# A change to a kernel

A Trainium2 kernel in Tile. Each change is traced through the code before it is run; then its result is given, and at the end why.

## The inputs

From the reference program:

~~~python
D_MODEL = 1024
BATCH = 1
SEQ = 512
DEPTH = 2
HEAD_DIM = 64
H_FOX = 8
H_SB = 8
N_HEADS = H_FOX + H_SB
MIX_WIDTH = N_HEADS * HEAD_DIM
ATTN_IN = 3 * MIX_WIDTH + H_FOX
CONV_WIDTH = D_MODEL
CONV_K = 3
FFN_CONV_K = 3
D_FF = 2816
Q_BLOCK = 128
N_ATTN = (DEPTH + 1) // 2
N_CONV = DEPTH // 2
EPS = 1e-6
kernel_name = 'fox_stickbreak_shortconv_hybrid'
_drawn_inputs = setup_inputs
def setup_inputs(seed: int = 0) -> dict:
    key = jax.random.key(seed)
    ks = jax.random.split(key, 20)
    f32 = jnp.float32
    out_scale = (2 * DEPTH) ** -0.5
    def normal(k, shape, scale):
        return scale * jax.random.normal(k, shape, f32)
    def gain(k, shape):
        return 1.0 + 0.05 * jax.random.normal(k, shape, f32)
    x = jax.random.normal(ks[0], (BATCH, SEQ, D_MODEL), f32)
    attn_norm = gain(ks[1], (N_ATTN, D_MODEL))
    attn_w_in = normal(ks[2], (N_ATTN, D_MODEL, ATTN_IN), D_MODEL ** -0.5)
    attn_f_bias = jnp.linspace(1.0, 6.0, H_FOX, dtype=f32)[None, :] + normal(ks[3], (N_ATTN, H_FOX), 0.1)
    fox_q_gain = gain(ks[4], (N_ATTN, HEAD_DIM))
    fox_k_gain = gain(ks[5], (N_ATTN, HEAD_DIM))
    sb_q_gain = gain(ks[6], (N_ATTN, HEAD_DIM))
    sb_k_gain = gain(ks[7], (N_ATTN, HEAD_DIM))
    attn_w_out = normal(ks[8], (N_ATTN, MIX_WIDTH, D_MODEL), out_scale * MIX_WIDTH ** -0.5)
    conv_norm = gain(ks[9], (N_CONV, D_MODEL))
    conv_w_in = normal(ks[10], (N_CONV, D_MODEL, 3 * CONV_WIDTH), D_MODEL ** -0.5)
    conv_kernel = normal(ks[11], (N_CONV, CONV_K, CONV_WIDTH), CONV_K ** -0.5)
    conv_w_out = normal(ks[12], (N_CONV, CONV_WIDTH, D_MODEL), out_scale * CONV_WIDTH ** -0.5)
    ffn_norm = gain(ks[13], (DEPTH, D_MODEL))
    ffn_w_up = normal(ks[14], (DEPTH, D_MODEL, 2 * D_FF), D_MODEL ** -0.5)
    ffn_conv = normal(ks[15], (DEPTH, FFN_CONV_K, 2 * D_FF), FFN_CONV_K ** -0.5)
    ffn_w_down = normal(ks[16], (DEPTH, D_FF, D_MODEL), out_scale * D_FF ** -0.5)
    return {
        'x': x,
        'attn_norm': attn_norm, 'attn_w_in': attn_w_in, 'attn_f_bias': attn_f_bias,
        'fox_q_gain': fox_q_gain, 'fox_k_gain': fox_k_gain,
        'sb_q_gain': sb_q_gain, 'sb_k_gain': sb_k_gain, 'attn_w_out': attn_w_out,
        'conv_norm': conv_norm, 'conv_w_in': conv_w_in, 'conv_kernel': conv_kernel,
        'conv_w_out': conv_w_out,
        'ffn_norm': ffn_norm, 'ffn_w_up': ffn_w_up, 'ffn_conv': ffn_conv, 'ffn_w_down': ffn_w_down,
    }
def setup_inputs(seed=0):
    import zlib
    import numpy as np
    out = dict(_drawn_inputs(seed))
    spreads = {}
    factors = {'attn_norm': 2.715,
     'fox_q_gain': 8.0,
     'fox_k_gain': 8.0,
     'sb_q_gain': 7.914,
     'sb_k_gain': 8.0,
     'ffn_norm': 2.938,
     'conv_norm': 3.864}
    for name, (base, spread) in spreads.items():
        noise = np.random.default_rng([zlib.crc32(name.encode()), seed]).standard_normal(out[name].shape)
        drawn = base * np.exp(spread * noise) if base else spread * noise
        out[name] = __import__('jax').numpy.asarray(drawn.astype(out[name].dtype))
    for name, factor in factors.items():
        out[name] = (out[name] * factor).astype(out[name].dtype)
    return out
~~~

## The kernel

This version passes the check below.

~~~python
from contextlib import ExitStack
import concourse.bass as bass
import concourse.tile as tile
from concourse import mybir
from concourse._compat import with_exitstack
from concourse.masks import make_identity
F32 = mybir.dt.float32
F32R = mybir.dt.float32r
BF16 = mybir.dt.bfloat16
I32 = mybir.dt.int32
AF = mybir.ActivationFunctionType
ALU = mybir.AluOpType
AX = mybir.AxisListType
P = 128
S = 512
NB = S // P
D = 1024
ND = D // P
DFF = 2816
NF = DFF // P
HD = 64
EPS = 1e-6
MASKED = -1.0e30
CHUNK = 1056
AHEAD = 2
PT = 2
WB = 4
PRE = 12.0
SUM_STEP = 0.6
WARM = 34
HEADS, NORM0 = 4.0, 4.6
SUMS, ROWS = 3.0, 5.0
NSUMS, NROWS = 4.0, 3.0
FILL1, FILL2 = 1.0, 2.6
@with_exitstack
def trunk(
    ctx: ExitStack,
    tc: tile.TileContext,
    x, attn_norm, attn_w_in, attn_f_bias, fox_q_gain, fox_k_gain, sb_q_gain, sb_k_gain,
    attn_w_out, conv_norm, conv_w_in, conv_kernel, conv_w_out, ffn_norm, ffn_w_up,
    ffn_conv, ffn_w_down, out,
):
    nc = tc.nc
    act, dve, pe, pool = nc.scalar, nc.vector, nc.tensor, nc.gpsimd
    const = ctx.enter_context(tc.tile_pool(name="const", bufs=1))
    wp = ctx.enter_context(tc.tile_pool(name="wp", bufs=3))
    work = ctx.enter_context(tc.tile_pool(name="work", bufs=2))
    tiny = ctx.enter_context(tc.tile_pool(name="tiny", bufs=4))
    ps = ctx.enter_context(tc.tile_pool(name="ps", bufs=3, space=bass.MemoryType.PSUM))
    n_ps = [0]
    def bank(tag):
        n_ps[0] += 1
        return ps.tile([P, S], F32, tag=tag, name=f"ps{tag}{n_ps[0]}", bufs={"a": 2, "b": 4, "c": 2}[tag])
    def f32(ap):
        return ap.bitcast(F32)
    blank = tiny.tile([P, P], BF16, tag="blank", name="blank", bufs=1)
    nc.vector.memset(blank, 0.0)
    xin_scope = ExitStack()
    xin = xin_scope.enter_context(tc.tile_pool(name="xin", bufs=1))
    x_tok = xin.tile([P, NB, D], F32, tag="x", name="x_tok")
    xr = x[0].rearrange("(b p) d -> p b d", p=P)
    first = xin.tile([8, P], F32, tag="first", name="first")
    act.dma_start(first, attn_norm[0].rearrange("(t p) -> t p", p=P))
    heads_in = xin.tile([4, P], F32, tag="heads_in", name="heads_in")
    def load_heads():
        for i, g in enumerate((fox_q_gain, fox_k_gain, sb_q_gain, sb_k_gain)):
            nc.gpsimd.dma_start(heads_in[i:i + 1, :].rearrange("o (j d) -> o j d", j=2), g[:, None, :].to_broadcast([1, 2, HD]))
    def load_x(q):
        nc.sync.dma_start(x_tok[:, :, q * 256:(q + 1) * 256], xr[:, :, q * 256:(q + 1) * 256])
    load_x(0)
    warm = tiny.tile([P, 1], F32, tag="warm", name="warm", bufs=1)
    act.activation(warm, blank[:, 0:1], AF.Copy)
    spare = wp.tile([P, CHUNK], F32, tag="raw", name="spare")
    small = spare[0:48, 0:P]
    f_bias = const.tile([P, 8], F32, tag="f_bias", name="f_bias")
    taps_in = spare[0:66, 512:1024].rearrange("p (i c) -> p i c", c=P)
    def load_small():
        q = nc.gpsimd
        q.dma_start(f_bias, attn_f_bias.to_broadcast([P, 8]))
        q.dma_start(small[0:16, :], ffn_norm.rearrange("l (t p) -> (l t) p", p=P))
        q.dma_start(small[16:24, :], conv_norm[0].rearrange("(t p) -> t p", p=P))
        q.dma_start(small[24:48, :], conv_kernel[0].rearrange("j (t p) -> (j t) p", p=P))
        for layer in range(2):
            rows = ffn_conv[layer].rearrange("j (t p) -> (j t) p", p=P)
            for half in range(2):
                q.dma_start(taps_in[:, 2 * layer + half, :], rows[66 * half:66 * (half + 1), :])
    ident = const.tile([P, P], F32, tag="ident", name="ident")
    make_identity(nc, ident)
    ident16 = const.tile([P, P], BF16, tag="ident16", name="ident16")
    make_identity(nc, ident16)
    masks = []
    for i in range(2):
        m = const.tile([P, P], BF16, tag=f"mask{i}", name=f"mask{i}")
        pool.memset(m, 0.0)
        pool.affine_select(out=m, in_=m, pattern=[[-1, P]], compare_op=ALU.is_ge, fill=MASKED, base=-i, channel_multiplier=1)
        masks.append(m)
    head_ones = const.tile([P, 2], F32, tag="head_ones", name="head_ones")
    pool.memset(head_ones, 0.0)
    pool.memset(head_ones[0:HD, 0:1], 1.0)
    pool.memset(head_ones[HD:P, 1:2], 1.0)
    ones = const.tile([P, 1], F32, tag="ones", name="ones")
    pool.memset(ones, 1.0)
    gains = const.tile([P, 48], F32, tag="gains", name="gains")
    taps = const.tile([P, 4 * 66], F32, tag="taps", name="taps")
    first_gains = const.tile([P, 8], F32, tag="first_gains", name="first_gains")
    head_gains = const.tile([P, 4], F32, tag="head_gains", name="head_gains")
    def load_gains():
        t = bank("c")
        pe.transpose(t[:, 0:48], small, ident[0:48, 0:48])
        dve.tensor_copy(gains, t[:, 0:48])
        t = bank("c")
        for i in range(4):
            pe.transpose(t[:, i * 66:(i + 1) * 66], taps_in[:, i, :], ident[0:66, 0:66])
        dve.tensor_copy(taps, t[:, 0:4 * 66])
    def load_head_gains():
        t = bank("c")
        pe.transpose(t[:, 0:4], heads_in, ident[0:4, 0:4])
        dve.tensor_copy(head_gains, t[:, 0:4])
        for i in (0, 2):
            dve.tensor_scalar(head_gains[:, i:i + 1], head_gains[:, i:i + 1], HD ** -0.5, None, op0=ALU.mult)
    def gain_of(norm, f):
        return gains[:, norm + f:norm + f + 1]
    def ffn_tap(layer, j, t):
        i = (layer * 3 + j) * 44 + t
        return taps[:, i:i + 1]
    def conv_tap(j, t):
        i = 24 + j * 8 + t
        return gains[:, i:i + 1]
    def behind(later, earlier):
        tc.add_manual_dep(
            later.ins, earlier.ins.name,
            mybir.DependencyInfo(mybir.DependencyClass.NoSync, mybir.DependencyReason.DATA), reason="order",
        )
    clock, later, fillers, quota = [0.0], [], [], [0.0]
    def spend(us):
        clock[0] += us
        while later and later[0][0] <= clock[0]:
            later.pop(0)[2]()
    def after(us, fn):
        later.append((clock[0] + us, len(later), fn))
        later.sort(key=lambda e: e[0])
    def flush():
        while later:
            later.pop(0)[2]()
    def fill(us):
        quota[0] += us
        while quota[0] > 0 and fillers:
            before = clock[0]
            if next(fillers[0], None) is None:
                fillers.pop(0)
            quota[0] -= clock[0] - before
    def run(gen):
        for _ in gen:
            pass
    wanted, ready, at, halve = [], [], [0], {}
    def want(dram, k0, nk, c0, n, *more):
        wanted.append((dram, k0, nk, (c0, n) + more))
    def load(i):
        dram, k0, nk, parts = wanted[i]
        n = sum(parts[1::2])
        raw = wp.tile([P, CHUNK], F32, tag="raw", name=f"raw{i}")
        hi = wp.tile([P, CHUNK], F32R, tag="whi", name=f"whi{i}", bufs=3)
        lo = wp.tile([P, CHUNK], F32R, tag="wlo", name=f"wlo{i}", bufs=3)
        v = raw[:, 0:nk * n].rearrange("p (k c) -> p k c", c=n)
        to = 0
        for c0, width in zip(parts[::2], parts[1::2]):
            with nc.allow_non_contiguous_dma(reason="eight columns"):
                nc.sync.dma_start(
                    v[:, :, to:to + width], dram[k0 * P:(k0 + nk) * P, c0:c0 + width].rearrange("(k p) c -> p k c", p=P))
            to += width
        def part(a, b):
            at_ = slice(a * n, b * n)
            made = act.activation(hi[:, at_], raw[:, at_], AF.Copy)
            dve.tensor_tensor(lo[:, at_], raw[:, at_], f32(hi[:, at_]), op=ALU.subtract)
            return made
        halve[i] = part, nk
        return [t[:, 0:nk * n].rearrange("p (k c) -> p k c", c=n) for t in (hi, lo)]
    def split_all(i, last=None):
        part, nk = halve.pop(i)
        made = part(0, nk)
        if last is not None:
            behind(made, last)
    def weights(ahead=AHEAD):
        while len(ready) < min(len(wanted), at[0] + 1 + ahead):
            ready.append(load(len(ready)))
            split_all(len(ready) - 1)
        at[0] += 1
        return ready[at[0] - 1]
    def mm3(acc, w, rhs, first, last):
        pe.matmul(acc, w[0], rhs[0], start=first, stop=False)
        pe.matmul(acc, w[0], rhs[1], start=False, stop=False)
        pe.matmul(acc, w[1], rhs[0], start=False, stop=last)
        spend(0.65)
    h = const.tile([P, ND, S], F32, tag="h", name="h")
    hs_hi = const.tile([P, ND, S], F32R, tag="hs_hi", name="hs_hi")
    hs_lo = const.tile([P, ND, S], F32R, tag="hs_lo", name="hs_lo")
    class Norm:
        def __init__(self, name, base):
            self.name, self.base = name, base
            self.row, self.held = None, []
            self.acc = work.tile([P, S], F32, tag="y", name=f"nacc_{name}") if name != "n0" else None
        def feed(self, f, src):
            g = gain_of(self.base, f)
            act.activation(hs_hi[:, f, :], src, AF.Copy, scale=g)
            dve.scalar_tensor_tensor(hs_lo[:, f, :], src, g, f32(hs_hi[:, f, :]), op0=ALU.mult, op1=ALU.subtract)
            if f == 0:
                act.activation(self.acc, src, AF.Square)
            else:
                sq = work.tile([P, S], F32, tag="sq", name=f"sq_{self.name}{f}")
                act.activation(sq, src, AF.Square)
                dve.tensor_tensor(self.acc, self.acc, sq, op=ALU.add)
        def scale(self, sums):
            v = tiny.tile([P, NB], F32, tag="nv", name=f"nv_{self.name}")
            dve.tensor_scalar(v, sums, 1.0 / D, EPS, op0=ALU.mult, op1=ALU.add)
            self.col = const.tile([P, NB], F32, tag="ncol", name=f"ncol_{self.name}", bufs=2)
            rsqrt(self.col, v, NB, self.name)
            if self.name != "n0":
                after(NROWS, self.spread)
        def spread(self):
            self.row = work.tile([P, S], F32, tag="nrow", name=f"nrow_{self.name}", bufs=1)
            t = bank("c")
            for b in range(NB):
                pe.transpose(t[:, b * P:(b + 1) * P], self.col[:, b:b + 1].to_broadcast([P, P]), ident)
            act.activation(self.row, t, AF.Copy)
            for fn in self.held:
                fn()
        def scaled(self, fn):
            if self.row is None:
                self.held.append(fn)
            else:
                fn()
        def finish(self):
            def sums(b, t):
                pe.matmul(t[:, b:b + 1], self.acc[:, b * P:(b + 1) * P], ones, start=True, stop=True)
                if b == NB - 1:
                    self.scale(t[:, 0:NB])
                else:
                    after(SUM_STEP, lambda: sums(b + 1, t))
            after(NSUMS, lambda: sums(0, bank("c")))
    def rsqrt(dst, v, n, name):
        def t(tag, dt=F32):
            return tiny.tile([P, n], dt, tag=f"{tag}{n}", name=f"{tag}_{name}")
        half = t("rh")
        dve.tensor_scalar(half, v, -0.5, None, op0=ALU.mult)
        shifted = t("rs", I32)
        dve.tensor_scalar(shifted, v.bitcast(I32), 1, None, op0=ALU.logical_shift_right)
        guess = t("rg", I32)
        dve.tensor_scalar(guess, shifted, -1, 0x5F3759DF, op0=ALU.mult, op1=ALU.add)
        y = guess.bitcast(F32)
        for i in range(3):
            a = t("ra")
            dve.tensor_tensor(a, y, y, op=ALU.mult)
            b = t("rb")
            dve.tensor_tensor(b, a, half, op=ALU.mult)
            z = dst if i == 2 else t("ry")
            dve.scalar_tensor_tensor(z, b, 1.5, y, op0=ALU.add, op1=ALU.mult)
            y = z
    def split(hi, lo, src):
        act.activation(hi, src, AF.Copy)
        dve.tensor_tensor(lo, src, f32(hi), op=ALU.subtract)
    def causal_conv(dst, src, tap):
        act.activation(dst, src, AF.Copy, scale=tap(2))
        for j in (1, 0):
            d = 2 - j
            dve.scalar_tensor_tensor(dst[:, d:], src[:, 0:S - d], tap(j), dst[:, d:], op0=ALU.mult, op1=ALU.add)
    w_in, w_out = attn_w_in[0], attn_w_out[0]
    QKV = 3 * D
    def want_qk(p):
        want(w_in, 0, 8, D + p * P, P)
        want(w_in, 0, 8, p * P, P)
    def want_v(g):
        for k in range(0, 8, 4):
            want(w_in, k, 4, 2 * D + g * 256, 256, *((QKV, 8) if g == 0 else ()))
    def want_out(g):
        for o in range(0, ND, 2):
            want(w_out, 4 * g, 4, o * P, 256)
    want_qk(0)
    for g, ps_ in enumerate(((1, 2), (3, 4), (5, 6), (7,))):
        if g == 0:
            want_v(0)
        for p_ in ps_:
            want_qk(p_)
        if g < 3:
            want_v(g + 1)
    want_out(0)
    want_out(1)
    def want_ffn(layer):
        for j in range(NF):
            want(ffn_w_up[layer], 0, 8, j * P, P)
            want(ffn_w_up[layer], 0, 8, DFF + j * P, P)
    def want_down():
        for o in range(ND):
            for k0, nk in ((0, 8), (8, 7), (15, 7)):
                want(ffn_w_down[0], k0, nk, o * P, P)
    def want_last():
        for c in range(2):
            for k in range(0, NF, 2):
                want(ffn_w_down[1], k, 2, c * 512, 512)
    want_ffn(0)
    want_down()
    for o in range(ND):
        for part in (2, 1, 0):
            want(conv_w_in[0], 0, 8, part * D + o * P, P)
    for o in range(ND):
        want(conv_w_out[0], 0, 8, o * P, P)
    want_ffn(1)
    want_last()
    def hs(k):
        return hs_hi[:, k, :], hs_lo[:, k, :]
    def products(acc, w):
        for k in range(ND):
            mm3(acc, (w[0][:, k, :], w[1][:, k, :]), hs(k), k == 0, k == ND - 1)
            yield 1
    def project(acc, w):
        run(products(acc, w))
    def mixed(g):
        return (ap_.tile([P, 4, S], F32R, tag="o_hi", name=f"o_hi{g}", bufs=2),
                ap_.tile([P, 4, S], F32R, tag=("o_lo", "dl")[g], name=f"o_lo{g}"))
    def choose():
        one = const.tile([P, 4, 4], F32, tag="one", name="one")
        pool.memset(one, 0.0)
        for j in range(4):
            for e in range(2):
                pool.affine_select(
                    out=one[:, j, :], in_=one[:, j, :], pattern=[[-1, 4]], compare_op=ALU.not_equal,
                    fill=1.0, base=-(e * HD + 4 * j), channel_multiplier=1,
                )
        both = const.tile([P, 2, 4], F32, tag="both", name="both")
        pool.tensor_tensor(both, one[:, 0::2, :], one[:, 1::2, :], op=ALU.add)
        two = const.tile([P, 4, 2], F32, tag="two", name="two")
        pool.tensor_tensor(two, one[:, :, 0:2], one[:, :, 2:4], op=ALU.add)
        by = const.tile([P, 4], F32, tag="by", name="by")
        pool.tensor_tensor(by, two[:, :, 0], two[:, :, 1], op=ALU.add)
        cols = const.tile([P, 4], F32, tag="cols", name="cols")
        pool.tensor_tensor(cols[:, 0:2], by[:, 0:2], by[:, 2:4], op=ALU.add)
        pool.tensor_tensor(cols[:, 2:4], by[:, 0::2], by[:, 1::2], op=ALU.add)
        pool.tensor_scalar(cols[:, 3:4], cols[:, 3:4], -1.0, None, op0=ALU.mult)
        sel = {n: cols[:, i:i + 1] for i, n in enumerate(("hi", "lo", "q", "-k"))}
        for p in range(4):
            sel["q", p], sel["k", p] = (both[:, i, p:p + 1] for i in range(2))
        return sel
    gate = const.tile([P, NB, 8], F32, tag="gate", name="gate")
    def log_gate():
        m, e = (tiny.tile([P, NB, 8], F32, tag=n, name=n, bufs=1) for n in ("gm", "ge"))
        dve.scalar_tensor_tensor(e, gate, -1.0, gate, op0=ALU.mult, op1=ALU.max)
        act.activation(e, e, AF.Exp, scale=-1.0)
        act.activation(e, e, AF.Ln, bias=1.0)
        dve.tensor_scalar(m, gate, 0.0, None, op0=ALU.min)
        dve.tensor_tensor(m, m, e, op=ALU.subtract)
        wide = work.tile([P, S], F32, tag="u0", name="fwide").rearrange("p (b c) -> p b c", b=NB)
        pool.memset(wide, 0.0)
        src = m.rearrange("p b (q e) -> p b e q", e=2)
        for j in range(4):
            dve.tensor_copy(wide.rearrange("p b (e c) -> p b e c", e=2)[:, :, :, 4 * j:4 * j + 4], src)
        after(5.0, lambda: decay(wide))
    def decay(wide):
        t = bank("c")
        for b in range(NB):
            pe.transpose(t[:, b * P:(b + 1) * P], wide[:, b, :], ident)
        cum = work.tile([P, S], F32, tag="y", name="cum")
        dve.tensor_tensor_scan(cum, t, wide.rearrange("p b c -> p (b c)"), 0.0, op0=ALU.add, op1=ALU.bypass)
        hi = aw.tile([P, S], F32R, tag="qk_hi0", name="fhi")
        lo = aw.tile([P, S], F32R, tag="qk_lo0", name="flo")
        split(hi, lo, cum)
        dve.tensor_scalar(f32(lo), f32(lo), sel["lo"], None, op0=ALU.mult)
        both = work.tile([P, S], F32, tag="u0", name="fboth")
        dve.scalar_tensor_tensor(both, f32(hi), sel["hi"], f32(lo), op0=ALU.mult, op1=ALU.add)
        for p in range(4):
            dve.tensor_scalar(dl[:, p, :], both, sel["q", p], sel["k", p], op0=ALU.mult, op1=ALU.add)
        dve.tensor_scalar(dr, both, sel["-k"], sel["q"], op0=ALU.mult, op1=ALU.add)
        done.add("decay")
    v_tiles = {}
    def values(g):
        ws = [weights(), weights(AHEAD - 1)]
        v = v_tiles[g] = ap_.tile([P, NB, 4, 2, HD], F32R, tag="v", name=f"v{g}", bufs=2)
        n = 256 if g else 264
        for b in range(NB):
            acc = bank("a")
            tok = slice(b * P, (b + 1) * P)
            for k in range(ND):
                w = ws[k // 4]
                mm3_rhs(acc[:, 0:n], (hs_hi[:, k, tok], hs_lo[:, k, tok]), (w[0][:, k % 4, :], w[1][:, k % 4, :]), k == 0, k == ND - 1)
                spend(0.33)
                yield 1
            r = norm.col[:, b:b + 1]
            src = acc[:, 0:256].rearrange("p (h d) -> p h d", d=HD)
            act.activation(v[:, b, :, 0, :], src, AF.Copy, scale=r)
            dve.scalar_tensor_tensor(v[:, b, :, 1, :], src, r, f32(v[:, b, :, 0, :]), op0=ALU.mult, op1=ALU.subtract)
            if g == 0:
                dve.scalar_tensor_tensor(gate[:, b, :], acc[:, 256:264], r, f_bias, op0=ALU.mult, op1=ALU.add)
        done.add(("v", g))
    def mm3_rhs(acc, lhs, w, first, last):
        pe.matmul(acc, lhs[0], w[0], start=first, stop=False)
        pe.matmul(acc, lhs[0], w[1], start=False, stop=False)
        pe.matmul(acc, lhs[1], w[0], start=False, stop=last)
    rx2 = const.tile([P, NB], F32, tag="rx2", name="rx2")
    def square_norm():
        dve.tensor_tensor(rx2, norm.col, norm.col, op=ALU.mult)
        dve.tensor_scalar(rx2, rx2, 1.0 / HD, None, op0=ALU.mult)
    halves, q_scale, done = {}, {}, set()
    def need(what):
        while what not in done:
            assert fillers
            fill(0.5)
    def queries_keys(p):
        fox = p < 4
        v = tiny.tile([P, NB, 2, 2], F32, tag="qv", name=f"qv{p}")
        r = tiny.tile([P, NB, 2, 2], F32, tag="qr", name=f"qr{p}")
        kept, got = {}, {}
        halves[p] = got
        def pair(i):
            got[i] = [aw.tile([P, S], F32R, tag=f"qk_{n}{i}", name=f"qk_{n}{p}{i}", bufs=2) for n in ("hi", "lo")]
            return got[i]
        def sums(i, sq, b, t):
            pe.matmul(t[:, 2 * b:2 * b + 2], sq[:, b * P:(b + 1) * P], head_ones, start=True, stop=True)
            if b == NB - 1:
                dve.tensor_tensor(
                    v[:, :, i, :], t[:, 0:2 * NB].rearrange("p (b h) -> p b h", b=NB),
                    rx2[:, :, None].to_broadcast([P, NB, 2]), op=ALU.mult,
                )
                if i == 1:
                    scales()
            else:
                after(SUM_STEP, lambda: sums(i, sq, b + 1, t))
        def scales():
            vf, rf = (t.rearrange("p b i h -> p (b i h)") for t in (v, r))
            dve.tensor_scalar(vf, vf, EPS, None, op0=ALU.add)
            rsqrt(rf, vf, 16, f"qk{p}")
            rf = r.rearrange("p b i h -> p b (i h)")
            dve.tensor_tensor(rf, rf, norm.col[:, :, None].to_broadcast([P, NB, 4]), op=ALU.mult)
            if not fox:
                s = q_scale[p] = aw.tile([P, 2, NB, 2], F32, tag="qscale", name=f"qscale{p}", bufs=3)
                dve.tensor_copy(s[:, 0], r[:, :, 1, :])
                dve.tensor_scalar(s[:, 1], r[:, :, 1, :], -1.0, None, op0=ALU.mult)
            wides = {}
            for i in kept:
                wides[i] = work.tile([P, S], F32, tag="u0", name=f"qwide{p}{i}").rearrange("p (b h d) -> p b h d", b=NB, h=2)
                dve.tensor_copy(wides[i], r[:, :, i, :][:, :, :, None].to_broadcast([P, NB, 2, HD]))
            after(ROWS, lambda: rows(wides))
        def rows(wides):
            for i in kept:
                t = bank("c")
                for b in range(NB):
                    pe.transpose(t[:, b * P:(b + 1) * P], wides[i][:, b].rearrange("p h d -> p (h d)"), ident)
                n = work.tile([P, S], F32, tag="y", name=f"qn{p}{i}")
                dve.tensor_tensor(n, kept[i], t, op=ALU.mult)
                split(*pair(i), n)
            done.add(("qk", p))
        for i in range(2):
            acc = bank("a")
            yield from products(acc, weights())
            sq = work.tile([P, S], F32, tag="sq", name=f"sq_{p}{i}")
            act.activation(sq, acc, AF.Square)
            g = head_gains[:, (0 if fox else 2) + (1 - i):][:, 0:1]
            if i == 1 and not fox:
                hi, lo = pair(i)
                act.activation(hi, acc, AF.Copy, scale=g)
                dve.scalar_tensor_tensor(lo, acc, g, f32(hi), op0=ALU.mult, op1=ALU.subtract)
            else:
                kept[i] = work.tile([P, S], F32, tag="u1", name=f"qk{p}{i}", bufs=3)
                act.activation(kept[i], acc, AF.Copy, scale=g)
            after(SUMS, lambda i=i, sq=sq: sums(i, sq, 0, bank("c")))
    def logits(p, b):
        fox = p < 4
        need(("qk", p))
        need("decay")
        (k_hi, k_lo), (q_hi, q_lo) = (halves[p][i] for i in range(2))
        n = (b + 1) * P
        wide = max(n, 256)
        tok = slice(b * P, n)
        ss = [bank("b") for _ in range(2)]
        for step, (ql, kl) in enumerate(((q_hi, k_hi), (q_hi, k_lo), (q_lo, k_hi))):
            for e in range(2):
                rows = slice(e * HD, (e + 1) * HD)
                pe.matmul(ss[e][:, 0:wide], ql[rows, tok], kl[rows, 0:wide], start=step == 0, stop=False)
        if fox:
            for e in range(2):
                rows = slice(e * HD, (e + 1) * HD)
                pe.matmul(ss[e][:, 0:wide], dl[rows, p, tok], dr[rows, 0:wide], start=False, stop=False)
        for e in range(2):
            pe.matmul(ss[e][:, tok], ident16, masks[0 if fox else 1], start=False, stop=True)
        spend((4 if fox else 3) * wide * 0.00044 + 0.12)
        ws = []
        for e in range(2):
            s = ss[e]
            w = aw.tile([P, S], F32, tag="w", name=f"w{p}{b}{e}", bufs=WB)
            ws.append(w)
            if fox:
                top = tiny.tile([P, 1], F32, tag="top", name=f"top{p}{b}{e}")
                dve.reduce_max(top, s[:, 0:n], axis=AX.X, negate=True)
                total = tiny.tile([P, 1], F32, tag="total", name=f"total{p}{b}{e}")
                act.activation(w[:, 0:n], s[:, 0:n], AF.Exp, bias=top, accum_out=total)
                inv = tiny.tile([P, 1], F32, tag="inv", name=f"inv{p}{b}{e}")
                dve.reciprocal(inv, total)
                dve.tensor_scalar(w[:, 0:n], w[:, 0:n], inv, None, op0=ALU.mult)
            else:
                scale = q_scale[p]
                rest = aw.tile([P, S], F32, tag="rest", name=f"rest{p}{b}{e}")
                act.activation(rest[:, 0:n], s[:, 0:n], AF.Sigmoid, scale=scale[:, 1, b, e:e + 1])
                act.activation(w[:, 0:n], s[:, 0:n], AF.Sigmoid, scale=scale[:, 0, b, e:e + 1])
                back = rest[:, 1:n][:, ::-1]
                dve.tensor_tensor_scan(back, back, back, 1.0, op0=ALU.mult, op1=ALU.bypass)
                dve.tensor_tensor(w[:, 0:n - 1], w[:, 0:n - 1], rest[:, 1:n], op=ALU.mult)
        return ws
    pts = {}
    def turn(p, b, ws):
        half, n = b // 2, (b + 1) * P
        if b % 2 == 0:
            pts[p, half] = []
            for e in range(2):
                both = [aw.tile([P, NB, 256], F32R, tag=f"pt{i}", name=f"pt{p}{half}{e}{i}", bufs=PT) for i in range(2)]
                for t in both:
                    pool.memset(f32(t[:, 2 * half + 1, 0:P]), 0.0)
                pts[p, half].append(both)
        at_ = slice((b % 2) * P, (b % 2 + 1) * P)
        for e in range(2):
            t = bank("c")
            for k in range(b + 1):
                pe.transpose(t[:, k * P:(k + 1) * P], ws[e][:, k * P:(k + 1) * P], ident)
            src = t[:, 0:n].rearrange("p (k q) -> p k q", q=P)
            hi, lo = pts[p, half][e]
            act.activation(hi[:, 0:b + 1, at_], src, AF.Copy)
            dve.tensor_tensor(lo[:, 0:b + 1, at_], src, f32(hi[:, 0:b + 1, at_]), op=ALU.subtract)
        spend(0.22 * (b + 1))
    def weigh(p, half):
        need(("v", p // 2))
        v = v_tiles[p // 2]
        acc = bank("a")
        to = slice(half * 256, (half + 1) * 256)
        last = 2 * half + 1
        for e in range(2):
            hi, lo = pts[p, half][e]
            for k in range(last + 1):
                w = v[:, k, 2 * (p % 2) + e].rearrange("p i d -> p (i d)")
                pe.matmul(acc[:, e * 256:(e + 1) * 256], w, hi[:, k, :], start=k == 0, stop=False)
                pe.matmul(acc[:, e * 256:(e + 1) * 256], w, lo[:, k, :], start=False, stop=k == last)
        spend(0.44 * (last + 1))
        if p == 4 and half == 0:
            o_tiles[1] = mixed(1)
        o_hi, o_lo = o_tiles[p // 4]
        total = work.tile([P, S], F32, tag="y", name=f"o{p}{half}")[:, 0:256]
        for e in range(2):
            own, other = (slice(i * HD, (i + 1) * HD) for i in (e, 1 - e))
            cols = slice(e * 256, (e + 1) * 256)
            act.activation(total[own, :], acc[other, cols], AF.Copy)
            dve.tensor_tensor(total[own, :], acc[own, cols], total[own, :], op=ALU.add)
        split(o_hi[:, p % 4, to], o_lo[:, p % 4, to], total)
    def output(g, done):
        o_hi, o_lo = o_tiles[g]
        for o in range(ND):
            if o % 2 == 0:
                w = weights()
            acc = bank("a")
            c = slice((o % 2) * P, (o % 2 + 1) * P)
            for k in range(4):
                mm3(acc, (w[0][:, k, c], w[1][:, k, c]), (o_hi[:, k, :], o_lo[:, k, :]), k == 0, k == 3)
                yield 1
            done(o, acc)
    def residual(o, acc):
        dve.tensor_tensor(h[:, o, :], acc, h[:, o, :], op=ALU.add)
    t = bank("c")
    for _ in range(WARM):
        pe.matmul(t[:, 0:P], blank, blank, start=True, stop=True)
    t = bank("c")
    pe.transpose(t[:, 0:8], first, ident[0:8, 0:8])
    dve.tensor_copy(first_gains, t[:, 0:8])
    norm = Norm("n0", 0)
    sums0 = const.tile([P, NB], F32, tag="sums0", name="sums0")
    taken = {}
    def take(f):
        t = taken[f] = bank("bbbbccbb"[f])
        for b in range(NB):
            pe.transpose(t[:, b * P:(b + 1) * P], x_tok[:, b, f * P:(f + 1) * P], ident)
        g = first_gains[:, f:f + 1]
        made = act.activation(hs_hi[:, f, :], t, AF.Copy, scale=g)
        dve.scalar_tensor_tensor(hs_lo[:, f, :], t, g, f32(hs_hi[:, f, :]), op0=ALU.mult, op1=ALU.subtract)
        return made
    def keep(f):
        t = taken.pop(f)
        if f % 2:
            act.activation(h[:, f, :], t, AF.Copy)
        else:
            dve.tensor_copy(h[:, f, :], t)
    def squares(b):
        sq = xin.tile([P, D], F32, tag="sq0", name=f"sq0{b}")
        behind(act.activation(sq, x_tok[:, b, :], AF.Square, accum_out=sums0[:, b:b + 1]), last_taken)
    ready.append(load(0))
    for q in range(1, 4):
        load_x(q)
    for i in range(1, 1 + AHEAD):
        ready.append(load(i))
    load_heads()
    after(HEADS, load_head_gains)
    qk0 = queries_keys(0)
    part, nk = halve.pop(0)
    for f in range(0, ND, 2):
        for i in range(2):
            last_taken = take(f + i)
            if f == 0:
                part(i * nk // 2, (i + 1) * nk // 2)
        if f == 2:
            keep(0)
            keep(1)
        for i in range(2):
            next(qk0)
    for i in range(1, 1 + AHEAD):
        split_all(i, last_taken)
    for f in range(2, ND):
        after(0.6 * (f - 1), lambda f=f: keep(f))
    for b in range(NB):
        after(0.5 + b, lambda b=b: squares(b))
    after(NORM0, lambda: (norm.scale(sums0), square_norm()))
    for k in range(ND):
        next(qk0)
    flush()
    xin_scope.close()
    attn = ExitStack()
    ap_ = attn.enter_context(tc.tile_pool(name="attn", bufs=1))
    aw = attn.enter_context(tc.tile_pool(name="aw", bufs=2))
    o_tiles = {0: mixed(0)}
    dl = ap_.tile([P, 4, S], F32R, tag="dl", name="dl")
    dr = ap_.tile([P, S], F32R, tag="dr", name="dr")
    sel = choose()
    run(qk0)
    load_small()
    run(values(0))
    log_gate()
    load_gains()
    for g, ps_ in enumerate(((1, 2), (3, 4), (5, 6), (7,))):
        fillers.extend(queries_keys(p) for p in ps_)
        if g < 3:
            fillers.append(values(g + 1))
    blocks = [(p, b) for p in range(8) for b in range(NB)]
    waiting = {}
    fill(PRE)
    for g in range(len(blocks) + 2):
        if g < len(blocks):
            waiting[g] = logits(*blocks[g])
            fill(FILL1)
        if g >= 2 and blocks[g - 2][1] % 2:
            p, b = blocks[g - 2]
            weigh(p, b // 2)
            if (p, b) == (3, 3):
                fillers.append(output(0, residual))
        if 1 <= g <= len(blocks):
            turn(*blocks[g - 1], waiting.pop(g - 1))
            fill(FILL2)
    fill(1e9)
    def residual_out(o, acc, nxt):
        dve.tensor_tensor(h[:, o, :], acc, h[:, o, :], op=ALU.add)
        nxt.feed(o, h[:, o, :])
    norm = Norm("n1", 0)
    run(output(1, lambda o, acc: residual_out(o, acc, norm)))
    norm.finish()
    attn.close()
    def up(layer, norm, a_hi, a_lo):
        def gate(j, accs):
            u = []
            for half, acc in enumerate(accs):
                y = work.tile([P, S], F32, tag="y", name=f"y{layer}{j}{half}")
                dve.tensor_tensor(y, acc, norm.row, op=ALU.mult)
                t = work.tile([P, S], F32, tag=f"u{half}", name=f"u{layer}{j}{half}", bufs=2 + half)
                causal_conv(t, y, lambda i: ffn_tap(layer, i, half * NF + j))
                u.append(t)
            act.activation(u[0], u[0], AF.Silu)
            dve.tensor_tensor(u[0], u[0], u[1], op=ALU.mult)
            split(a_hi[:, j, :], a_lo[:, j, :], u[0])
        for j in range(NF):
            accs = []
            for half in range(2):
                accs.append(bank("ab"[half]))
                project(accs[-1], weights())
            norm.scaled(lambda j=j, accs=accs: gate(j, accs))
    def mlp_tiles(pool_):
        return [pool_.tile([P, NF, S], F32R, tag=f"a{i}", name=f"a_{i}") for i in range(2)]
    with tc.tile_pool(name="mlp0", bufs=1) as mp:
        a_hi, a_lo = mlp_tiles(mp)
        up(0, norm, a_hi, a_lo)
        norm = Norm("n2", 16)
        for o in range(ND):
            acc = bank("ab"[o % 2])
            k = 0
            for nk in (8, 7, 7):
                w = weights()
                for kk in range(nk):
                    mm3(acc, (w[0][:, kk, :], w[1][:, kk, :]), (a_hi[:, k, :], a_lo[:, k, :]), k == 0, k == NF - 1)
                    k += 1
            residual_out(o, acc, norm)
        norm.finish()
    with tc.tile_pool(name="mix", bufs=1) as mp:
        y_hi = mp.tile([P, ND, S], F32R, tag="y_hi", name="y_hi")
        y_lo = mp.tile([P, ND, S], F32R, tag="y_lo", name="y_lo")
        def mix(o, accs, norm):
            u, c, b_ = accs
            y = work.tile([P, S], F32, tag="y", name=f"cy{o}")
            dve.tensor_tensor(y, u, norm.row, op=ALU.mult)
            cg = work.tile([P, S], F32, tag="u0", name=f"cc{o}")
            dve.tensor_tensor(cg, c, norm.row, op=ALU.mult)
            dve.tensor_tensor(y, cg, y, op=ALU.mult)
            t = work.tile([P, S], F32, tag="u1", name=f"ct{o}", bufs=3)
            causal_conv(t, y, lambda i: conv_tap(i, o))
            bg = work.tile([P, S], F32, tag="u0", name=f"cb{o}")
            dve.tensor_tensor(bg, b_, norm.row, op=ALU.mult)
            dve.tensor_tensor(t, t, bg, op=ALU.mult)
            split(y_hi[:, o, :], y_lo[:, o, :], t)
        for o in range(ND):
            accs = []
            for part in range(3):
                accs.append(bank("bab"[part]))
                project(accs[-1], weights())
            norm.scaled(lambda o=o, accs=accs: mix(o, accs, norm))
        norm = Norm("n3", 8)
        for o in range(ND):
            w = weights()
            acc = bank("ab"[o % 2])
            for k in range(ND):
                mm3(acc, (w[0][:, k, :], w[1][:, k, :]), (y_hi[:, k, :], y_lo[:, k, :]), k == 0, k == ND - 1)
            residual_out(o, acc, norm)
        norm.finish()
    with tc.tile_pool(name="mlp1", bufs=1) as mp:
        a_hi, a_lo = mlp_tiles(mp)
        up(1, norm, a_hi, a_lo)
        for c in range(2):
            accs = [bank("ab"[b % 2]) for b in range(NB)]
            kept = {}
            def step(k, b, w):
                tok = slice(b * P, (b + 1) * P)
                mm3_rhs(accs[b], (a_hi[:, k, tok], a_lo[:, k, tok]),
                        (w[0][:, k % 2, :], w[1][:, k % 2, :]), k == 0, k == NF - 1)
            def residual_in(b):
                t = bank("c")
                for f in range(4):
                    pe.transpose(t[:, f * P:(f + 1) * P], h[:, 4 * c + f, b * P:(b + 1) * P], ident)
                kept[b] = work.tile([P, S], F32, tag=("y", "u0")[b // 2], name=f"r{c}{b}")
                act.activation(kept[b], t, AF.Copy)
            k0 = NF - 2 * (AHEAD + 1)
            for k in range(k0):
                if k % 2 == 0:
                    w = weights()
                for b in range(NB):
                    step(k, b, w)
                if k % 2 and k // 2 < NB:
                    residual_in(k // 2)
            ws = [weights(AHEAD - i) for i in range(AHEAD + 1)]
            for b in range(NB):
                for k in range(k0, NF):
                    step(k, b, ws[(k - k0) // 2])
                dve.tensor_tensor(kept[b], accs[b], kept[b], op=ALU.add)
                nc.sync.dma_start(out[0, b * P:(b + 1) * P, c * 512:(c + 1) * 512], kept[b])
_INS = [
    "x", "attn_norm", "attn_w_in", "attn_f_bias", "fox_q_gain", "fox_k_gain", "sb_q_gain", "sb_k_gain",
    "attn_w_out", "conv_norm", "conv_w_in", "conv_kernel", "conv_w_out", "ffn_norm", "ffn_w_up",
    "ffn_conv", "ffn_w_down",
]
def kernel(**inputs):
    import numpy as np
    import concourse.bacc as bacc
    from concourse.bass_utils import run_bass_kernel_spmd
    nc = bacc.Bacc("TRN2", target_bir_lowering=False, num_devices=1)
    arrays, args = {}, []
    for name in _INS:
        a = np.ascontiguousarray(inputs[name])
        arrays[f"in_{name}"] = a
        args.append(nc.dram_tensor(f"in_{name}", a.shape, mybir.dt.from_np(a.dtype), kind="ExternalInput").ap())
    args.append(nc.dram_tensor("out_0", (1, S, D), F32, kind="ExternalOutput").ap())
    with tile.TileContext(nc) as tc:
        trunk(tc, *args)
    r = run_bass_kernel_spmd(nc, [arrays], core_ids=[0])
    return r.results[0]["out_0"]
~~~

## The check

Each version is built for the chip and then run in the instruction-level simulator with its race detector on. The run must end, and the outputs must be finite and agree with the reference within bounds. A version can fail by a data race, a semaphore race, a deadlock, NaN or inf, wrong values, a read of memory that it has not written, or a refusal by the build. The simulator fills memory that was never written with NaN and refuses most reads of bytes that still belong to an earlier tile. Tile gives a tile its slot at its first write; tiles of one tag take their slots in the order in which the code first writes them, while other ready work may be reordered; a deadlock over slots is found when the kernel is built.

## Change 1, to the kernel above

~~~diff
--- before.py
+++ after.py
@@ -720,33 +720,46 @@
     with tc.tile_pool(name="mlp1", bufs=1) as mp:
         a_hi, a_lo = mlp_tiles(mp)
         up(1, norm, a_hi, a_lo)
+        def turned_out(f):
+            t = mp.tile([P, S], F32, tag="turned", name=f"turned{f}", bufs=2)
+            dve.transpose(t, h[:, f, :])
+            for i in range(4):
+                c = f * P + 32 * i
+                with nc.allow_non_contiguous_dma(reason="blocks of 32 by 32"):
+                    act.dma_start(
+                        out[0, :, c:c + 32].rearrange("(j r) c -> r j c", r=32),
+                        t[32 * i:32 * (i + 1), :].rearrange("r (j c) -> r j c", c=32))
         for c in range(2):
-            accs = [bank("ab"[b % 2]) for b in range(NB)]
+            accs = [[(bank("ab"[b % 2]), slice(0, S))] for b in range(NB)]
+            if c == 1:
+                accs[-1] = [(bank("ab"[i])[:, 0:S // 2], slice(i * S // 2, (i + 1) * S // 2)) for i in range(2)]
             kept = {}
-            def step(k, b, w):
+            def step(k, b, w, part=None):
                 tok = slice(b * P, (b + 1) * P)
-                mm3_rhs(accs[b], (a_hi[:, k, tok], a_lo[:, k, tok]),
-                        (w[0][:, k % 2, :], w[1][:, k % 2, :]), k == 0, k == NF - 1)
+                for acc, cols in accs[b] if part is None else [part]:
+                    mm3_rhs(acc, (a_hi[:, k, tok], a_lo[:, k, tok]),
+                            (w[0][:, k % 2, cols], w[1][:, k % 2, cols]), k == 0, k == NF - 1)
             def residual_in(b):
-                t = bank("c")
-                for f in range(4):
-                    pe.transpose(t[:, f * P:(f + 1) * P], h[:, 4 * c + f, b * P:(b + 1) * P], ident)
                 kept[b] = work.tile([P, S], F32, tag=("y", "u0")[b // 2], name=f"r{c}{b}")
-                act.activation(kept[b], t, AF.Copy)
+                act.dma_start(kept[b], out[0, b * P:(b + 1) * P, c * 512:(c + 1) * 512])
             k0 = NF - 2 * (AHEAD + 1)
             for k in range(k0):
                 if k % 2 == 0:
                     w = weights()
                 for b in range(NB):
                     step(k, b, w)
-                if k % 2 and k // 2 < NB:
-                    residual_in(k // 2)
+                if c == 0 and k < ND:
+                    turned_out(k)
+                if k >= ND and k < ND + NB:
+                    residual_in(k - ND)
             ws = [weights(AHEAD - i) for i in range(AHEAD + 1)]
             for b in range(NB):
-                for k in range(k0, NF):
-                    step(k, b, ws[(k - k0) // 2])
-                dve.tensor_tensor(kept[b], accs[b], kept[b], op=ALU.add)
-                nc.sync.dma_start(out[0, b * P:(b + 1) * P, c * 512:(c + 1) * 512], kept[b])
+                for part in accs[b]:
+                    for k in range(k0, NF):
+                        step(k, b, ws[(k - k0) // 2], part)
+                    acc, cols = part
+                    dve.tensor_tensor(kept[b][:, cols], acc, kept[b][:, cols], op=ALU.add)
+                    nc.sync.dma_start(out[0, b * P:(b + 1) * P, c * 512 + cols.start:c * 512 + cols.stop], kept[b][:, cols])
 _INS = [
     "x", "attn_norm", "attn_w_in", "attn_f_bias", "fox_q_gain", "fox_k_gain", "sb_q_gain", "sb_k_gain",
     "attn_w_out", "conv_norm", "conv_w_in", "conv_kernel", "conv_w_out", "ffn_norm", "ffn_w_up",
~~~

### Trace

1. Hunks, in order.
 - `turned_out(f)` is new. It adds pool `mp` tag `turned` (bufs 2, 2048 bytes per partition each), one `dve.transpose` of `h[:, f, :]`, and four `act.dma_start` stores into `out`.
 - `accs` becomes a list of (accumulator, column slice) lists. For `c == 1` its last entry is replaced by two half-width accumulators from `bank("ab"[i])`. This touches PSUM tags `a` and `b`.
 - `step` gains `part` and loops over the parts of a block.
 - `residual_in` loses its four PE transposes, its `c` bank and its ACT copy. It now loads `kept[b]` back from `out`.
 - The k loop calls `turned_out(k)` for `c == 0`, k 0..7, and `residual_in(k - ND)` for k 8..11.
 - The tail loops over parts, adds by columns and stores by columns.

2. `turned_out` indexing. `h[p, f, s]` holds feature 128f+p of token s. The Trainium skill's VectorE page says the transpose works on independent 32×32 blocks, so `t[32i+r, 32j+c]` = `h[32i+c, f, 32j+r]`, which is feature 128f+32i+c of token 32j+r. The store pairs `t[32i+r, 32j+c]` with `out[0, 32j+r, 128f+32i+c]`. For f=0, i=0 it covers columns 0..31; for f=7, i=3 it covers columns 992..1023. The map is right and in bounds. The inner `c` is local to the function, so the loop's `c` is unharmed.

3. Operands. Source and target are both fp32 in SBUF, 128 by 512, multiples of 32. The source is the final `h`, whose last writes are the `residual_out` calls before `up(1, ...)`. The DMA sides are 32×16×32 on both ends, and partitions step only in dim 0. No PSUM operand reaches a DMA.

4. Space, because `turned` is added beside the large `mlp1` tiles.
 - `const`: 49152 for `h`, `hs_hi`, `hs_lo`, plus about 3136 for the small tiles, gives 52288.
 - `wp`: 9 × 4224 = 38016.
 - `work`: y 2, sq 2, u0 2, u1 3, nrow 1, ten of 2048, gives 20480.
 - `tiny`: about 3872.
 - `mlp1`: 2 × 22 × 512 × 4 = 90112, plus 4096 for `turned`.
 The total is 208864 bytes against about 208 KiB. It fits by about 4000 bytes.

5. Read-back through `out`. Does `act.dma_start(kept[b], out[0, ...])` wait for the `turned_out` stores? For c=0, b=0 it reads tokens 0..127, columns 0..511, which the stores of f 0..3 wrote. All of these are on the ACT queue, but the DMA page of the Trainium skill warns that two DMAs on one queue are not ordered, and that only the completion semaphore orders a read behind a write. So safety needs a dependency on the DRAM tensor. The printed lines write no explicit one, and whether Tile records one for an external tensor is not printed. This stays open as a possible race. The later overwrite by `nc.sync.dma_start(out...)` is ordered behind the read-back, because it goes through the add on `kept[b]`.

6. PSUM slots, c = 0. `bank` sets bufs a=2, b=4, c=2, eight banks in all. `"ab"[b % 2]` for b 0..3 gives a, b, a, b: two `a` and two `b` tiles live. That fits.

7. PSUM slots, c = 1. The comprehension again makes four tiles: a, b, a, b. Then `accs[-1] = [(bank("ab"[i])[:, 0:S // 2], ...) for i in range(2)]` makes one more `a` and one more `b`. The original fourth tile (tag `b`) is dropped without being written, so it takes no slot. The tiles written are:
 - `accs[0]`: a
 - `accs[1]`: b
 - `accs[2]`: a
 - `accs[3][0]`: a
 - `accs[3][1]`: b
 Tag `b` needs two of four. Tag `a` needs three of two. Are all three `a` tiles alive together?

8. First trip of c = 1, k = 0. Once c=0's adds have freed the `a` slots, `step(0, 0, w)` takes one for `accs[0]`, and `step(0, 2, w)` takes the other for `accs[2]`. `step(0, 3, w)` loops over `accs[3]`, and its first matmul is the first write of the third `a` tile. It needs a slot. `accs[0]` has its last accessor at `dve.tensor_tensor(kept[b][:, cols], acc, ...)` in the tail, after k = 21. `accs[2]` is later still. Neither is free at k = 0.

9. Could the scheduler pass the blocked matmul and finish `accs[0]` first? The matmuls of `accs[0]` for k = 1 and on are separate work and may be taken early. They need weights, though. `want_last` gives 11 loads for c=1, two k each, in tags `raw`, `whi`, `wlo`, three slots each. The hi/lo tile of load 0 is also read by the blocked `accs[3][0]` steps for k = 0 and 1, so it is not released. At most three loads, k = 0..5, can be resident. `accs[0]` stops after k = 5, while its last step needs k = 21, from load 10. The cycle is: third `a` tile waits for `accs[0]`'s add; that add waits for later weights; a later weight slot waits for the readers of load 0; one of those readers is the matmul on the third `a` tile. No order breaks it.

10. Could the third `a` tile be written first instead, with another of the three waiting? Tiles of one tag are first written in code order, so `accs[0]` and `accs[2]` come first. Any choice would leave one `a` tile short anyway, as every block reads every weight load.

11. Remaining places.
 - `step` slices weight columns 0..255 and 256..511, and each half has its own bank, with `start` at k = 0 and `stop` at k = 21, so `first_mm` in one half clears nothing of the other.
 - In the tail, `part` is passed, so each half runs k = 16..21 once.
 - `residual_in` runs at k 8..11, below k0 = 16, and keeps two tiles per tag in `y` and `u0`, with two slots each.
 - The stores of halves reach `c * 512 + cols.start` to `cols.stop`, which tile 512..1023 for c = 1.

12. Weighing. The possible DRAM race of step 5 depends on tracking that the lines do not show, and could appear only in simulation. The slot cycle of steps 7 to 9 holds on every schedule and is met while the kernel is built, so it comes first. The forecast is a deadlock over the `a` PSUM slots.

Verdict before the run: it deadlocks (chance of passing: 3 in 100).

### Result

The version deadlocked.

~~~text
DeadlockException: Deadlock detected!
Tile psa377_9664 (needed by I-9693, InstMatmult from kernel.py::393) is waiting for a slot of tag 'a' of pool 'ps' (bufs=2); all of that tag's slots are held by psa373_9660, psa375_9662.
Tile whi190_9715 (needed by I-9718, InstActivation from kernel.py::173) is waiting for a slot of tag 'whi' of pool 'wp' (bufs=3); all of that tag's slots are held by whi187_9667, whi188_9673, whi189_9679.
Tile raw193_9822 (needed by I-9825, InstDMACopy from kernel.py::168) is waiting for a slot of tag 'raw' of pool 'wp' (bufs=3); all of that tag's slots are held by raw190_9714, raw191_9750, raw192_9786.
If the tiles on a line above must be live at the same time, raise bufs= for their tag or give some of them another tag.
  line 779, in kernel: with tile.TileContext(nc) as tc:
~~~

## Trying a fix

Steps 7 to 9 found this fault. psa373 and psa375 are `accs[0]` and `accs[2]` of `c == 1`, and psa377 is the first half of `accs[-1]`. whi187 to whi189 are its first three loads. Both halves can take tag `b`.

~~~diff
--- before.py
+++ after.py
@@ -733,5 +733,5 @@
             accs = [[(bank("ab"[b % 2]), slice(0, S))] for b in range(NB)]
             if c == 1:
-                accs[-1] = [(bank("ab"[i])[:, 0:S // 2], slice(i * S // 2, (i + 1) * S // 2)) for i in range(2)]
+                accs[-1] = [(bank("b")[:, 0:S // 2], slice(i * S // 2, (i + 1) * S // 2)) for i in range(2)]
             kept = {}
             def step(k, b, w, part=None):
~~~

Second trip: two written `a` tiles in two slots, three `b` tiles in four. The last `b` tile may wait for `accs[1]` of `c == 0`, whose add needs only earlier weights, so no cycle forms. Banks and SBUF totals stay unchanged. The main risk is the read-back of `out` from step 5: if Tile does not order it behind the `turned_out` stores, a race that the deadlock hid appears. Chance of passing: 72 in 100.

The patched version passed the check.

The run confirms that the one-line patch closes the deadlock and that the simulator reports no race on the read-back of `out`; the patched version was not run on a chip. It cures the fault and keeps both halves, each in its own bank. The printed lines show no other place to mend.

## Why change 1 failed

A tag can have no more tiles live at once than its `bufs`, and a wait for a slot ends only if at least one of the holders of the tag's slots can finish without the waiting instruction. The rule comes from the code's `bufs` and from the allocation rule stated with the check. Before the change the second trip made a, b, a, b, which filled the two `a` slots exactly.

On a chip. The build stops while the instructions are being ordered, so no program exists and nothing reaches a chip.

The trace in hindsight. The forecast of a deadlock was right, by the real cause. Steps 7 to 9 decided it.

Step 5 left open whether the read-back waits for the `turned_out` stores. The patched version keeps those stores and that read-back unchanged and passes with the race detector on, so the simulator reported no race there. It also carries over the space of step 4, the transpose map of step 2 and the column halves of step 11, and passes with them.

To carry over. When an accumulator is split into parts that stay open together, count the live tiles of each PSUM tag against its `bufs`, then check whether the blocked matmul also holds weight slots that the slot's current holders need to finish.
